# A change to a kernel

A Trainium2 kernel in raw Bass. Each change is traced through the code before it is run; then its result is given, and at the end why.

## The inputs

From the reference program:

~~~python
D_MODEL = 1024
BATCH = 1
SEQ = 256
DEPTH = 1
MIX_WIDTH = D_MODEL
FNET_WIDTH = MIX_WIDTH // 2
FNET_GROUPS = 4
FNET_GROUP_DIM = FNET_WIDTH // FNET_GROUPS
HEAD_DIM = 64
N_Q_HEADS = (MIX_WIDTH - FNET_WIDTH) // HEAD_DIM
N_KV_HEADS = 2
GQA_GROUP = N_Q_HEADS // N_KV_HEADS
ATTN_WIDTH = N_Q_HEADS * HEAD_DIM
KV_WIDTH = N_KV_HEADS * HEAD_DIM
IN_WIDTH = FNET_WIDTH + ATTN_WIDTH + 2 * KV_WIDTH
D_FF = 2752
GRID_W = 64
AXIS_DIM = HEAD_DIM // 2
ROPE_THETA = 10000.0
Q_BLOCK = 128
EPS = 1e-6
DEPTH_2 = 2
N_A = DEPTH_2 // 2
N_B = DEPTH_2 - N_A
CONV_W = 3
N_HEADS = 8
HEAD_DIM_2 = D_MODEL // N_HEADS
BLOCK = 256
TOPK = 3
Q_CHUNK = 32
ROT_DIM = HEAD_DIM_2 // 4
ROPE_THETA_2 = 500000.0
MEM_LEN = 256
MEM_HEADS = 4
MEM_HEAD_DIM = D_MODEL // MEM_HEADS
D_FF_2 = ((8 * D_MODEL + 3 * 256 - 1) // (3 * 256)) * 256
_drawn_inputs = setup_inputs
def setup_inputs(seed=0):
    out = dict(first_inputs(seed))
    for name, value in second_inputs(seed + 1).items():
        if name != "x":
            out[name + "_2"] = value
    return out
def setup_inputs(seed=0):
    import zlib
    import numpy as np
    out = dict(_drawn_inputs(seed))
    spreads = {}
    factors = {'fnet_b': 2.73,
     'q_norm': 8.0,
     'k_norm': 8.0,
     'norm_mem_2': 8.0,
     'norm_memkv_2': 8.0,
     'norm_ffn_2': 3.566,
     'norm_final_2': 2.799,
     'kv_norm_2': 8.0}
    for name, (base, spread) in spreads.items():
        noise = np.random.default_rng([zlib.crc32(name.encode()), seed]).standard_normal(out[name].shape)
        drawn = base * np.exp(spread * noise) if base else spread * noise
        out[name] = __import__('jax').numpy.asarray(drawn.astype(out[name].dtype))
    for name, factor in factors.items():
        out[name] = (out[name] * factor).astype(out[name].dtype)
    return out
~~~

## The kernel

This version passes the check below. Parts that the changes do not touch are left out, as marked.

~~~python
from contextlib import ExitStack
import numpy as np
import concourse.bass as bass
from concourse import mybir
F32 = mybir.dt.float32
F32R = mybir.dt.float32r
I32 = mybir.dt.int32
ALU = mybir.AluOpType
ACT = mybir.ActivationFunctionType
AX = mybir.AxisListType
P = 128
S = 256
D = 1024
KB = D // P
KP = KB // 2
NT = S // P
TILE = 16
RING = 3
FF = 22
WARM = 12
LAST = 2752 % P
EPS = 1e-6
GQ_DIM, MEM_DIM, MOBA_DIM = 64, 256, 128
GQ_HEADS = 10
MEM0 = [("v", 0), ("q", 0), ("q", 1), ("q", 2), ("q", 3), ("v", 1), ("v", 2), ("v", 3)]
MOBA = [("k", 0), ("k", 1), ("v", 0), ("q", 0), ("q", 1), ("k", 2), ("q", 2), ("v", 1), ("k", 3), ("q", 3), ("v", 2), ("v", 3),
        ("m", 0), ("m", 1)]
MEM1 = [("q", 0), ("q", 1), ("v", 0), ("k", 2), ("q", 2), ("k", 3), ("q", 3), ("v", 1), ("v", 2), ("v", 3)]
GQA = [("k", j) for j in range(KP)]
PARTS = {"gqa": GQA, "mem0": MEM0, "moba": MOBA, "mem1": MEM1}
STREAM = [
    ("gu0", FF), ("down0", FF // 2), ("w_in", 5), ("gqa", len(GQA)), ("w_out", KP),
    ("gu1", FF), ("down1", FF // 2), ("conv_in", 12), ("conv_out", KP),
    ("mem0", len(MEM0)), ("mem_o0", KP), ("gu2", FF), ("down2", FF // 2),
    ("moba", len(MOBA)), ("moba_o", KP), ("mem1", len(MEM1)), ("mem_o1", KP), ("gu3", FF), ("down3", FF // 2),
]
ADDS = ["down0", "w_out", "down1", "conv_out", "mem_o0", "down2", "moba_o", "mem_o1", "down3"]
ADD = {n: i for i, n in enumerate(ADDS)}
DOWNS = {n: i for i, n in enumerate(a for a in ADDS if a.startswith("down"))}
FIRST, COUNT = {}, {}
_t = 0
for _name, _n in STREAM:
    FIRST[_name], COUNT[_name] = _t, _n
    _t += _n
TILES = _t
DOWN_HALVES = [(d, i) for d in range(2) for i in range(FF // 2)]
A, B, C, DD = range(4)
PAIRS = [
    ("gu0", [A, B, C] * 7 + [A]), ("down0", [B, C, DD, A]),
    ("w_in", [B, C, A, B, A]), ("gqa", [A, B, A, B]), ("w_out", [A, B, A, B]),
    ("gu1", [A, C, B] * 7 + [A]), ("down1", [C, B, DD, A]),
    ("conv_in", [C, B, A] * 4), ("conv_out", [C, B, A, C]),
    ("mem0", [B, A, C, B] + [A, B] * 2), ("mem_o0", [A, B, A, B]),
    ("gu2", [A, C, B] * 7 + [A]), ("down2", [C, B, DD, A]),
    ("moba", [B, A, C, B, A] + [B, A] * 4 + [B]), ("moba_o", [A, B, A, B]),
    ("mem1", [A, C, B] + [A, B] * 3 + [A]), ("mem_o1", [B, A, B, A]),
    ("gu3", [B, C, A] * 7 + [B]), ("down3", [C, A, DD, B]),
]
NARROW = ("w_in", "moba")
PAIR, OUT, EMPTIED, REST, RESTS = {}, {}, {}, {}, []
_count, _emptied = {"drained": 0, "copied_out": 0}, {}
for _name, _pairs in PAIRS:
    for _j, _p in enumerate(_pairs):
        PAIR[_name, _j] = _p
        EMPTIED[_name, _j] = _emptied.get(_p)
        if _name in ADD:
            _emptied[_p] = ("added", KP * ADD[_name] + _j + 1)
            continue
        _by = "copied_out" if _name == "moba" and MOBA[_j][0] in "qv" else "drained"
        _count[_by] += 1
        OUT[_name, _j] = _emptied[_p] = (_by, _count[_by])
        if _name not in NARROW:
            REST[_name, _j] = len(RESTS)
            RESTS.append((_name, _j))
AHEAD = {"gqa": 1, "mem0": 4, "moba": 5, "mem1": 3}
O0, O1 = ("o", 0), ("o", 1)
PIECES = {
    "gqa": {0: ([(1, 0, 4)], [(1, 4, 6)]), 1: ([], [(1, 6, 8), (2, 0, 2)]), 2: ([], [(2, 2, 6)]), 3: ([], [(2, 6, 8), (3, 0, 3)]),
            4: ([], [(3, 3, 7)]), 5: ([], [(3, 7, 8), (O0, 0, 3)]), 6: ([], [(O0, 3, 6)]), 7: ([], [(O0, 6, 7), (O1, 0, 3)], [(O1, 3, 7)])},
    "mem0": {0: ([(4, 0, 4)], [(4, 4, 8), (5, 0, 4)]), 1: ([], [(5, 4, 8), (6, 0, 4)]), 2: ([], [(6, 4, 8), (7, 0, 5)]),
             3: ([(7, 5, 8)], [(O0, 0, 6)], [(O1, 0, 6)])},
    "moba": {0: ([(5, 0, 8)], [(6, 0, 8)]), 1: ([], [(7, 0, 8)]), 2: ([], [(8, 0, 8)]), 3: ([], [(9, 0, 8), (10, 0, 6)]),
             4: ([], [(10, 6, 8), (11, 0, 5)]), 5: ([], [(11, 5, 8), (12, 0, 5)]), 6: ([], [(12, 5, 8), (13, 0, 4)]),
             7: ([], [(13, 4, 8), (O0, 0, 3)], [(O0, 3, 7)])},
    "mem1": {0: ([(3, 0, 8), (4, 0, 8), (5, 0, 2)], [(5, 2, 8), (6, 0, 8)]), 1: ([], [(7, 0, 8), (8, 0, 3)]),
             2: ([], [(8, 3, 8), (9, 0, 4)]), 3: ([(9, 4, 8)], [(O0, 0, 6)], [(O1, 0, 6)])},
}
OUTPUT = {"gqa": "w_out", "mem0": "mem_o0", "moba": "moba_o", "mem1": "mem_o1"}
BEGUN = {OUTPUT[kind]: {j[1]: k1 for steps in units.values() for step in steps for j, _, k1 in step if j in (O0, O1)}
         for kind, units in PIECES.items()}
ROPES = [p for p in MOBA if p[0] in "qk"]
VECTORS = [("ffn1_norm", KB), ("mix_norm", KB), ("ffn2_norm", KB), ("final_norm", KB), ("norm_mix0", KB),
           ("norm_mix1", KB), ("norm_mem0", KB), ("norm_mem1", KB), ("norm_memkv0", KB), ("norm_memkv1", KB),
           ("norm_ffn0", KB), ("norm_ffn1", KB), ("norm_final", KB), ("kv_norm", KB), ("conv_w", 3 * KB),
           ("fnet_b", 4), ("q_norm", 1), ("k_norm", 1)]
CONSTS = [("head_ones", 2), ("ident", P), ("axial_cos", S), ("axial_sin", S), ("causal", P), ("inv_freq", 1)]
FOURIER = [("dft_feature", 2 * P), ("dft_cos", NT * S), ("dft_sin", NT * S)]
def columns(table):
    at, out = 0, {}
    for name, n in table:
        out[name] = (at, at + n)
        at += n
    return out, at
VCOL, NV = columns(VECTORS)
CCOL, NC = columns(CONSTS)
FCOL, NF = columns(FOURIER)
SUMS = ["x0", "mem", "mix", "ffn2", "mix0", "mem0", "ffn0", "mix1", "mem1", "ffn1", "final"]
SUM = {n: i for i, n in enumerate(SUMS)}
FOLDED = [n for n in SUMS if n not in ("mix0", "final")]
FOLD = {n: i for i, n in enumerate(FOLDED)}
DIAGS = ["x0", "mem", "mix", "ffn2", "mix0", "mix0 first", "ffn0", "mix1", "ffn1", "final"]
DIAG = {n: i + 1 for i, n in enumerate(DIAGS)}
OPERANDS = ["x0", "memkv0", "mix", "ffn2", "mix0", "mem0", "ffn0", "memkv1", "kv", "mix1", "mem1", "ffn1"]
OPERAND = {n: i for i, n in enumerate(OPERANDS)}
GQ_UNITS = [(b, half) for b in range(4) for half in range(2)]
UNITS = {"gqa": 8, "mem0": 4, "moba": 8, "mem1": 4}
UNIT0 = {"gqa": 0, "mem0": 8, "moba": 12, "mem1": 20}
SCALE = {"gqa": GQ_DIM ** -0.5, "mem0": MEM_DIM ** -0.5, "moba": MOBA_DIM ** -0.5, "mem1": MEM_DIM ** -0.5}
TWO_PI = 2 * np.pi
# ... lines 120 to 122 left out
TURN = (_C1, _C2, _C3, float(TWO_PI - _C1 - _C2 - _C3))
ROUND = 1.5 * 2 ** 23
HALVES_SWAPPED = [(i + 16) % 32 for i in range(32)]
PI_BELOW = 3.1415925
ROOT_GUESS = float(0x5F3759DF)
ROOT_STEPS = 3
def program(nc, weights, x_t, mem_t, vectors, consts, fourier, fnet_w, positions, out_t):
    ctx = ExitStack()
    with ctx:
        def sb(name, shape, dt=F32):
            return ctx.enter_context(nc.sbuf_tensor(name, shape, dt))
        def sem(name):
            return ctx.enter_context(nc.semaphore(name))
# ... lines 136 to 143 left out
        k_t = sb("k_t", [P, KB, S])
        v_s = sb("v_s", [P, NT, D])
# ... lines 146 to 162 left out
        col_x = sb("col_x", [P, NT])
        col_m = sb("col_m", [P, NT])
# ... lines 165 to 172 left out
        mem = k_t[:]
# ... lines 174 to 177 left out
        bank = ctx.enter_context(nc.psum_tensor("bank", [P, 8, 2 * S], F32))
# ... lines 179 to 181 left out
        def pair_banks(name, j):
            return bank[:, 2 * PAIR[name, j]:2 * PAIR[name, j] + 2, :]
        def v(name, i=0):
            if name == "gain2":
                return gain2[:, i:i + 1]
            a = VCOL[name][0] + i
            return vec[:, a:a + 1]
        def c(name):
            a, b = CCOL[name]
            return con[:, a:b]
        def both(t, n=2, rows=P):
            return t.rearrange("p (o s) -> p o s", o=1).to_broadcast([rows, n, S])
        def rows_of(tile, k0, k1):
            return tile.rearrange("p (m k) c -> p m k c", m=2)[:, :, k0:k1, :]
        def pair(b):
            return slice(2 * b, 2 * b + 2)
# ... lines 198 to 205 left out
        tile_done = sem("tile_done")
        rest_copied, drained, copied_out = sem("rest_copied"), sem("drained"), sem("copied_out")
# ... lines 208 to 211 left out
        squared, folded, summed = sem("squared"), sem("folded"), sem("summed")
        factor, spread, spread_taken = sem("factor"), sem("spread"), sem("spread_taken")
        linked = sem("linked")
        trig_ready, trig_done = sem("trig_ready"), sem("trig_done")
# ... lines 216 to 228 left out
        EMPTIES = {"added": added, "drained": drained, "copied_out": copied_out}
        def out_of(engine, name, j):
            by, count = OUT[name, j]
            engine.wait_ge(EMPTIES[by], count)
        CONST_DMAS = 2 * 16
        FOURIER_DMAS = 4 * 16
        def landings(t):
            n = 0
            for u in range(t % RING, t + 1, RING):
                halves = any(FIRST[d] <= u < FIRST[d] + COUNT[d] for d in DOWNS)
                n += 0 if u < RING else 2 if halves else 1
            return 16 * n
        def plan(kind):
            units = []
            for n in range(UNITS[kind]):
                if kind == "gqa":
                    b, half = GQ_UNITS[n]
                    rows = slice(half * GQ_DIM, (half + 1) * GQ_DIM)
                    units.append(dict(q=[q_t[rows, b, :]], k=[gk_t[rows, :]], v=[v_s[:, :, 0:P]],
                                      rows=rows, blocks=(4 + b, 5 + b), causal=False))
                elif kind == "moba":
                    units.append(dict(q=[q_t[:, n, :]], k=[k_t[:, n, :]], v=[v_s[:, :, n * P:(n + 1) * P]],
                                      rows=slice(0, P), blocks=(n, n + 1), causal=True, v_tile=MOBA.index(("v", n // 2))))
                else:
                    parts = PARTS[kind]
                    units.append(dict(q=[q_t[:, 2 * n + i, :] for i in range(2)],
                                      k=[k_t[:, 2 * n + i, :] for i in range(2)],
                                      v=[v_s[:, :, (2 * n + i) * P:(2 * n + i + 1) * P] for i in range(2)],
                                      rows=slice(0, P), blocks=(2 * n, 2 * n + 2), causal=False,
                                      qk_tile=max(parts.index(p) for p in (("q", n), ("k", n)) if p in parts),
                                      v_tile=parts.index(("v", n))))
            return units
        def ended(kind, n, i):
            return [piece[0] for piece in PIECES[kind][n][i] if piece[-1] == KB]
        block = ctx.enter_context(nc.Block())
        @block.sync
        def _(sp):
            for b in range(KP):
                sp.dma_start(rows_of(raw[0][:], 2 * b, 2 * b + 2), rows_of(weights[0], 2 * b, 2 * b + 2)).then_inc(start_landed[b], 16)
            for i in range(2 * (RING - 1)):
                t, a, b = 1 + i // 2, i % 2 * KB // 2, (i % 2 + 1) * KB // 2
                sp.dma_start(rows_of(raw[t][:], a, b), rows_of(weights[t], a, b)).then_inc(start_landed[KP + i], 16)
            sp.dma_start(con[:], consts).then_inc(const_landed, 16)
            sp.dma_start(pos, positions).then_inc(const_landed, 16)
            def tiles(t0, t1):
                for t in range(t0, t1):
                    sp.wait_ge(weight_lo, t - RING + 1)
                    sp.dma_start(raw[t % RING][:], weights[t]).then_inc(landed[t % RING], 16)
            def down_tiles(n):
                t0 = FIRST[f"down{n}"]
                for i in range(FF // 2):
                    slot = (t0 + i) % RING
                    sp.wait_ge(weight_lo, t0 + i - RING + 1)
                    for half, (d, u) in enumerate(DOWN_HALVES[2 * i:2 * i + 2]):
                        sp.dma_start(raw[slot][:, 8 * half:8 * half + 8, :].rearrange("p (k m) c -> p k m c", k=2),
                                     weights[t0 + u].rearrange("p (k m) c -> p k m c", k=2)[:, :, 4 * d:4 * d + 4, :]
                                     ).then_inc(landed[slot], 16)
            tiles(RING, 2 * RING)
            sp.dma_start(mem, mem_t).then_inc(mem_landed, 16)
            tiles(2 * RING, 4 * RING)
            for name, dst in (("dft_feature", v_s[:, 0, 256:512]), ("dft_cos", v_s[:, 0, 512:1024]),
                              ("dft_sin", v_s[:, 1, 512:1024])):
                a, b = FCOL[name]
                sp.dma_start(dst, fourier[:, a:b]).then_inc(fourier_landed, 16)
            sp.dma_start(f_w, fnet_w).then_inc(fourier_landed, 16)
            tiles(4 * RING, FIRST["down0"])
            down_tiles(0)
            tiles(FIRST["w_in"], FIRST["down1"])
            down_tiles(1)
            tiles(FIRST["conv_in"], FIRST["gu2"] + 4)
            sp.wait_ge(a_scores, UNIT0["mem0"] + UNITS["mem0"])
            sp.dma_start(mem, mem_t).then_inc(mem_landed, 16)
            tiles(FIRST["gu2"] + 4, FIRST["down2"])
            down_tiles(2)
            tiles(FIRST["moba"], FIRST["down3"])
# ... lines 304 to 313 left out
            def conv():
                pool.wait_ge(spread_taken, SUM["mix0"] + 1)
                for p in range(KP):
                    for k in (2 * p, 2 * p + 1):
                        pool.tensor_scalar(x[:, k, :], x[:, k, :], v("final_norm", k), None, ALU.mult).then_inc(x_scaled, 1)
                    pool.wait_ge(x_scaled, 3 * p + 2)
                    pool.tensor_tensor(x[:, pair(p), :], x[:, pair(p), :], both(r_1[:]), ALU.mult).then_inc(x_scaled, 1)
                    pool.wait_ge(tap_whole, 2 * (p + 1))
                    pool.tensor_tensor(tap_s, tap_s, both(r_x[:]), ALU.mult).then_inc(tap_scaled, 1)
# ... lines 323 to 331 left out
        def _(pe):
            def with_hi(out, hi, a, first):
                return pe.matmul(out, hi, a.rearrange("p a s -> p (a s)"), start=first, stop=False, skip_group_check=True)
            def with_rest(out, lo, a, last):
                return pe.matmul(out[:, S:2 * S], lo, a[:, 0, :], start=False, stop=last, skip_group_check=True)
# ... lines 337 to 385 left out
            def operand(name):
                return lambda k: [(split_done, KP * OPERAND[name] + k // 2 + 1)] if k % 2 == 0 else []
            def emptied(name, j):
                if EMPTIED[name, j]:
                    by, count = EMPTIED[name, j]
                    pe.wait_ge(EMPTIES[by], count)
            def banks_for(name, j, fresh=True):
                if fresh:
                    emptied(name, j)
                return pair_banks(name, j)
# ... lines 396 to 414 left out
            def spread_diagonal(count, half, at=stat):
                pe.wait_ge(factor, count)
                for t in range(NT):
                    mm = pe.matmul(at[:, half, t * P:(t + 1) * P], ones[:], diag[:, t, :], start=True, stop=True)
                mm.then_inc(spread, 1)
            def spread_factor(name):
                spread_diagonal(DIAG[name], 1, acc[0] if name == "final" else stat)
            def norm(name, start=False):
                if start:
                    return {1: {7: lambda: sums(name)}, 2: {5: lambda: spread_factor(name)}}
                if name not in DIAG:
                    return {1: {1: lambda: sums(name)}}
                return {1: {1: lambda: sums(name)}, 2: {1: lambda: spread_factor(name)}}
# ... lines 428 to 458 left out
                def pass_begins(d):
                    if d:
                        pe.wait_ge(spread_taken, SUM[norm_name] + 1)
                    emptied(name, 2 * d)
                    emptied(name, 2 * d + 1)
# ... lines 464 to 483 left out
            def residual(name, ready, b0=0, b1=KP, ks=None):
                for b in range(b0, b1):
                    k0, k1 = ks or (BEGUN.get(name, {}).get(b, 0), KB)
                    square_tile(FIRST[name] + b, banks_for(name, b, k0 == 0), h, ready=ready if b < 2 else None, ks=(k0, k1),
                                cuts=(6,) if b == 0 and k0 < 6 < k1 else ())
            def part(kind, j, ks=(0, KB), **more):
                what = PARTS[kind][j][0]
                t, out = FIRST[kind] + j, banks_for(kind, j, ks[0] == 0)
                if kind == "moba":
                    src = h[:, KB:2 * KB] if what == "q" else mn if what == "m" else xn
                else:
                    src = xn if what == "q" else mn
                if what == "v":
                    value_tile(t, out, src, ks=ks, beside=more.get("beside", {}), narrow=kind in NARROW)
                else:
                    square_tile(t, out, src, ks=ks, narrow=kind in NARROW, **more)
            def attention(kind, ready):
                u0, units = UNIT0[kind], plan(kind)
                def pieces(n, i):
                    for j, k0, k1 in PIECES[kind][n][i]:
                        if j in (O0, O1):
                            residual(OUTPUT[kind], ready, j[1], j[1] + 1, (k0, k1))
                        else:
                            part(kind, j, ks=(k0, k1))
                def scores(*ns):
                    for n in ns:
                        u, a = u0 + n, units[n]
                        if u >= 2:
                            pe.wait_ge(a_exp, u - 1)
                        if "qk_tile" in a:
                            out_of(pe, kind, a["qk_tile"])
                        if kind == "moba":
                            pe.wait_ge(head_turned, ROPES.index(("q", n // 2)) + 1)
                        if kind == "gqa":
                            pe.wait_ge(qk_done, 2 if n < 4 else 3)
                    for t in range(NT):
                        keys = (t + 1) * P if units[ns[0]]["causal"] else S
                        for i in range(len(units[ns[0]]["q"])):
                            for n in ns:
                                a = units[n]
                                mm = pe.matmul(acc[(u0 + n) % 2][:, t, 0:keys], a["q"][i][:, t * P:(t + 1) * P],
                                               a["k"][i][:, 0:keys], start=i == 0, stop=i == len(a["q"]) - 1)
                    mm.then_inc(a_scores, len(ns))
                for j in range(AHEAD[kind]):
                    if PAIR[kind, j] == C:
                        out_of(pe, kind, j)
                paired = kind == "gqa"
                if paired:
                    scores(0, 1)
                else:
                    scores(0)
                    scores(1)
                for n, a in enumerate(units):
                    u = u0 + n
                    pieces(n, 0)
# ... lines 539 to 545 left out
                    mm.then_inc(a_turned, 1)
                    if n + 2 < len(units) and not paired:
                        scores(n + 2)
                    elif n + 2 < len(units) and n % 2 == 0:
                        scores(n + 2, n + 3)
                    pieces(n, 1)
                    if "v_tile" in a:
                        out_of(pe, kind, a["v_tile"])
                    pe.wait_ge(a_turned_copied, u + 1)
                    if u:
# ... lines 556 to 573 left out
            def head_sums():
                pe.wait_ge(qk_squared, 3)
                for t in range(NT):
                    for b in range(GQ_HEADS // 2):
                        at = GQ_HEADS * t + 2 * b
                        mm = pe.matmul(stat[:, 0, at:at + 2], qk_sq[b][:, t * P:(t + 1) * P], c("head_ones"),
                                       start=True, stop=True)
                mm.then_inc(qk_sum, 1)
            def head_factors():
                pe.wait_ge(qk_root, 1)
                for i in range(GQ_HEADS):
                    b, rows = i // 2, slice(i % 2 * GQ_DIM, (i % 2 + 1) * GQ_DIM)
                    for t in range(NT):
                        at = GQ_HEADS * t + i
                        mm = pe.matmul(acc[(b + 1) // 2][rows, (b + 1) % 2, t * P:(t + 1) * P],
                                       root[:, 1, at:at + 1].to_broadcast([P, GQ_DIM]), c("ident"), start=True, stop=True)
                    if i in (1, 5, 9):
                        mm.then_inc(qk_spread, 1)
            def feature_sums(g):
                out_of(pe, "w_in", 3 + g // 2)
                if g:
                    pe.wait_ge(f_feat_copied, g)
                for n in range(NT):
                    mm = pe.matmul(feat[:, n, :], work[:, g, n * P:(n + 1) * P], dft_feature, start=True, stop=True)
                mm.then_inc(f_feat, 1)
            for j in range(5):
                square_tile(FIRST["w_in"] + j, banks_for("w_in", j), xn, ready=operand("mix") if j == 0 else None, narrow=True,
                            beside={**norm("mix"), 3: {5: head_sums}, 4: {4: head_factors}}.get(j, {}))
# ... lines 602 to 634 left out
            def memory_attention(layer):
                kind = f"mem{layer}"
                first = PARTS[kind].index(("q", 0))
                for j in range(AHEAD[kind]):
                    part(kind, j, **(dict(ready=operand(kind)) if j == first else {}), beside=norm(kind).get(j - first, {}))
                attention(kind, lambda k: [(a_split, UNIT0[kind] + k // 2 + 1)])
            memory_attention(0)
            gate_up(2, "ffn0")
            down(2, "ffn0")
            for j in range(AHEAD["moba"]):
                part("moba", j, **({0: dict(ready=operand("kv")), 3: dict(ready=operand("mix1"))}.get(j, {})),
                     beside=norm("mix1").get(j, {}))
            attention("moba", lambda k: [(a_split, UNIT0["moba"] + k + 1)])
            memory_attention(1)
# ... lines 649 to 653 left out
        def _(act):
# ... lines 655 to 657 left out
            act.wait_ge(ones_set, 2)
            act.activation(small[:, 0, 0, :], ones[:, 0:NT], ACT.Copy)
            def split(t):
                if t >= TILES:
                    return
                act.wait_ge(landed[t % RING], landings(t))
                act.wait_ge(tile_done, t - RING + 1)
                act.activation(wt[t % RING][:, 0], raw[t % RING][:], ACT.Copy).then_inc(weight_hi, 1)
            def after(t):
                split(t + RING)
            def rest(name, j, col=None, factors=0):
                i, src = REST[name, j], pair_banks(name, j)[:, :, S:2 * S]
                act.wait_ge(tile_done, FIRST[name] + j + 1)
                if i >= 3:
                    out_of(act, *RESTS[i - 3])
                if col is None:
                    act.activation(rest_s[i % 3][:], src, ACT.Copy).then_inc(rest_copied, 1)
                else:
                    act.wait_ge(factor, factors)
                    for n in range(NT):
                        e = act.activation(rest_s[i % 3][:, n, :], src[:, n, :], ACT.Copy, scale=col[:, n:n + 1])
                    e.then_inc(rest_copied, 1)
            def rest_part(kind, j):
                what, i = PARTS[kind][j]
                if kind == "moba":
                    src = pair_banks(kind, j)
                    if what == "q":
                        act.wait_ge(tile_done, FIRST[kind] + j + 1)
                        act.activation(q_t[:, pair(i), :], src[:, :, 0:S], ACT.Copy).then_inc(copied_out, 1)
                    elif what == "v":
                        act.wait_ge(tile_done, FIRST[kind] + j + 1)
                        act.wait_ge(factor, DIAG["mix1"])
                        for n in range(NT):
                            e = act.activation(v_s[:, n, 2 * P * i:2 * P * (i + 1)], src[:, n, 0:S], ACT.Copy, scale=col_x[:, n:n + 1])
                        e.then_inc(copied_out, 1)
                elif what != "v":
                    rest(kind, j)
                else:
                    rest(kind, j, col_m, DIAG["mem"])
            def round_pair(b, src, gain, dst):
                for k in range(2 * b, 2 * b + 2):
                    e = act.activation(dst[:, k, 0, :], src[:, k, :], ACT.Copy, scale=v(gain, k))
                e.then_inc(rounded, 1)
            def square_pair(b, src):
                act.activation(work[:, pair(b), :], src[:, pair(b), :], ACT.Square).then_inc(squared, 1)
            def stream_pair(b, write, gain, name):
                act.wait_ge(added, KP * ADD[write] + b + 1)
                if gain:
                    round_pair(b, x, gain, xn)
                if b == 0:
                    act.wait_ge(summed, SUM[name])
                square_pair(b, x)
            def stream(write, gain, name):
                for b in range(KP):
                    stream_pair(b, write, gain, name)
                    if b < KP - 1:
                        after(FIRST[write] + b)
            def gate_up(n):
                phase = f"gu{n}"
                t0 = FIRST[phase]
                for j in range(FF):
                    rows = LAST if n < 2 and j == FF - 1 else P
                    if j == 0:
                        rest(phase, 0)
# ... lines 722 to 727 left out
                    gate = gu_s[j % 3][0:rows, 0, :]
                    out_of(act, phase, j)
                    act.activation(gate, gate, ACT.Silu).then_inc(gated, 1)
                    act.wait_ge(whole, FF * n + j + 1)
                    act.activation(h[0:rows, j, 0, :], gate, ACT.Copy).then_inc(h_rounded, 1)
                    if n == 0 and j == 3:
                        act.wait_ge(mem_landed, 16)
                        act.wait_ge(summed, SUM["mem"])
                        for b in range(KP):
                            square_pair(b, mem)
# ... lines 738 to 755 left out
            def attention(kind):
                u0, units = UNIT0[kind], plan(kind)
                def exponentials(n):
                    u, a = u0 + n, units[n]
                    act.wait_ge(a_max, u + 1)
                    if u >= 2:
                        act.wait_ge(a_turned, u - 1)
                    for t in range(NT):
                        keys = (t + 1) * P if a["causal"] else S
                        scale = SCALE[kind] if kind == "gqa" else q_scale[:, 0, t:t + 1]
                        e = act.activation(probs[u % 2][:, t, 0:keys], acc[u % 2][:, t, 0:keys], ACT.Exp, scale=scale,
                                           bias=small[:, u % 2, 1, t:t + 1], accum_out=small[:, u % 2, 2, t:t + 1])
                    e.then_inc(a_exp, 1)
                def pieces(n, i):
                    for j in ended(kind, n, i):
                        rest_part(kind, j)
                        if i == 0 or j != ended(kind, n, i)[-1]:
                            after(FIRST[kind] + j)
                def later(n):
                    for j in ended(kind, n, 1)[-1:]:
                        after(FIRST[kind] + j)
# ... lines 777 to 779 left out
                for n, a in enumerate(units):
# ... lines 781 to 786 left out
                    if a["causal"]:
                        act.activation(probs_t[u % 2][:, 0, :], acc[2][:, 0, :], ACT.Copy)
                        act.activation(probs_t[u % 2][:, 1, P:S], acc[2][:, 1, P:S], ACT.Copy).then_inc(a_turned_copied, 1)
                    else:
                        act.activation(probs_t[u % 2], acc[2], ACT.Copy).then_inc(a_turned_copied, 1)
                    if n:
                        later(n - 1)
# ... lines 794 to 798 left out
                    b0, b1 = a["blocks"]
                    act.activation(h[a["rows"], b0:b1, 0, :], acc[3][a["rows"], 0:b1 - b0, :], ACT.Copy).then_inc(a_rounded, 1)
                later(len(units) - 1)
            def start(i, tile, k0, k1, whole_tile):
                act.wait_ge(start_landed[i], 16)
                act.activation(rows_of(wt[tile][:, 0], k0, k1), rows_of(raw[tile][:], k0, k1),
                               ACT.Copy).then_inc(weight_hi if whole_tile else start_hi, 1)
            act.wait_ge(vec_landed, 16)
            for b in range(KP):
# ... lines 808 to 818 left out
            def memory_operand(gain):
                for b in range(KP):
                    round_pair(b, mem, gain, mn)
            down(0, "mix_norm", "mix", lambda: memory_operand("norm_memkv0"))
            for j in range(3):
# ... lines 824 to 826 left out
                dst = (work[:, 4, :], work[:, 5:7, :], scratch[:, 6:8, :])[j]
                act.activation(dst, src, ACT.Square).then_inc(qk_squared, 1)
            def features_copied(g):
                act.wait_ge(f_feat, g + 1)
                if g >= 2:
                    act.wait_ge(f_seq, g - 1)
                act.activation(probs[g % 2], feat, ACT.Copy).then_inc(f_feat_copied, 1)
            after(FIRST["w_in"] + 3)
            features_copied(0)
            act.wait_ge(v_turned, 1)
            act.activation(v_s[:, :, 0:P], acc[3][:, 0, :].rearrange("p (t d) -> p t d", t=NT), ACT.Copy).then_inc(v_copied, 1)
            for g in range(4):
                act.wait_ge(f_seq, g + 1)
                if g >= 2:
                    act.wait_ge(f_out, g - 1)
                act.activation(probs_t[g % 2][:, 0, :], seq[:, 0, :], ACT.Copy).then_inc(f_seq_copied, 1)
                if g < 3:
                    features_copied(g + 1)
# ... lines 845 to 853 left out
            def trig():
                act.wait_ge(trig_ready, 1)
                act.activation(m_sin[:], scratch[0:32, 6, :], ACT.Sin).then_inc(trig_done, 1)
                act.activation(m_cos[:], scratch[0:32, 7, :], ACT.Sin).then_inc(trig_done, 1)
            down(1, "gain2", "mix0", trig)
            for p in range(KP):
                for m in range(2):
# ... lines 861 to 864 left out
                    if p and m == 0:
                        act.wait_ge(y_split, p)
                    act.activation(tap_s[:, m, :], z_s[:, m, 2:S + 2], ACT.Copy, scale=v("conv_w", 2 * KB + k)).then_inc(tap_begun, 1)
                rest("conv_in", 3 * p + 2)
                after(FIRST["conv_in"] + 3 * p + 2)
                act.wait_ge(y_whole, p + 1)
                act.activation(h[:, pair(p), 0, :], tap_s, ACT.Copy).then_inc(y_rounded, 1)
            stream("conv_out", "norm_mem0", "mem0")
            after(FIRST["mem0"] - 1)
            def ahead(kind):
                for j in range(AHEAD[kind]):
                    rest_part(kind, j)
                    if j < AHEAD[kind] - 1:
                        after(FIRST[kind] + j)
# ... lines 879 to 883 left out
            def second_memory_operand():
                act.wait_ge(mem_landed, 32)
                memory_operand("norm_memkv1")
# ... lines 887 to 908 left out
        def _(dve):
            links = [0]
            def link(e):
                links[0] += 1
                e.then_inc(linked, 1)
                dve.wait_ge(linked, links[0])
            def split(t):
                if t >= TILES:
                    return
                dve.wait_ge(weight_hi, t + 1)
                dve.tensor_tensor(wt[t % RING][:, 1], raw[t % RING][:], wt[t % RING][:, 0].bitcast(F32),
                                  ALU.subtract).then_inc(weight_lo, 1)
            def after(t):
                split(t + RING - 1)
            def rest_pair(name, b, src, gain, dst):
                dve.wait_ge(rounded, KP * OPERAND[name] + b + 1)
                for k in range(2 * b, 2 * b + 2):
                    e = dve.scalar_tensor_tensor(dst[:, k, 1, :], src[:, k, :], v(gain, k), dst[:, k, 0, :].bitcast(F32),
                                                 ALU.mult, ALU.subtract)
                e.then_inc(split_done, 1)
            def add(out, home, scale):
                link(dve.scalar_tensor_tensor(home, out[:, :, S:2 * S], scale, home, ALU.mult, ALU.add))
                return dve.scalar_tensor_tensor(home, out[:, :, 0:S], scale, home, ALU.mult, ALU.add)
            def add_pair(write, b, scale):
                if write in DOWNS:
                    dve.wait_ge(acc_done, KP * DOWNS[write] + b + 1)
                else:
                    dve.wait_ge(tile_done, FIRST[write] + b + 1)
                add(pair_banks(write, b), x[:, pair(b), :], scale).then_inc(added, 1)
            def add_final_banks(write, scale, told=None):
                out = pair_banks(write, KP - 1)
                dve.wait_ge(acc_done, KP * DOWNS[write] + KP)
                e = add(out[:, 0:1], x[:, KB - 2:KB - 1, :], scale)
                if told:
                    e.then_inc(told, 1)
                dve.wait_ge(tile_done, FIRST[write] + FF // 2)
                add(out[:, 1:2], x[:, KB - 1:KB, :], scale).then_inc(added, 1)
            def stream(write, gain, name):
                for b in range(KP + 1):
                    if b < KP:
                        if write == "conv_out":
                            dve.wait_ge(x_scaled, 3 * (b + 1))
                        add_pair(write, b, 1.0)
                    if b:
                        rest_pair(name, b - 1, x, gain, xn)
                    if b < KP - 1:
                        after(FIRST[write] + b)
            def inverse_root(n, done=None):
                m, y, t = (root[:, i, 0:n] for i in range(3))
                link(dve.tensor_scalar(y.bitcast(I32), m.bitcast(I32), 1, None, ALU.logical_shift_right))
                link(dve.tensor_scalar(y.bitcast(I32), y.bitcast(I32), -1.0, ROOT_GUESS, ALU.mult, ALU.add))
                for step in range(ROOT_STEPS):
                    link(dve.tensor_tensor(t, y, y, ALU.mult))
                    link(dve.scalar_tensor_tensor(t, t, -0.5, m, ALU.mult, ALU.mult))
                    e = dve.scalar_tensor_tensor(y, t, 1.5, y, ALU.add, ALU.mult)
                    if done is not None and step == ROOT_STEPS - 1:
                        e.then_inc(done, 1)
                    else:
                        link(e)
            def on_diagonal(col):
                for t in range(NT):
                    e = dve.tensor_scalar(diag[:, t, :], c("ident"), col[:, t:t + 1], None, ALU.mult)
                e.then_inc(factor, 1)
            def factors(name, col, at=stat):
                dve.wait_ge(summed, SUM[name] + 1)
                link(dve.tensor_scalar(root[:, 0, 0:NT], at[:, 0, 0:NT], 1.0 / D, EPS, ALU.mult, ALU.add))
                inverse_root(NT)
                if name == "final":
                    on_diagonal(root[:, 1, 0:NT])
                elif name in DIAG:
                    link(dve.tensor_copy(col[:], root[:, 1, 0:NT]))
                    on_diagonal(col)
                else:
                    dve.tensor_copy(col[:], root[:, 1, 0:NT]).then_inc(spread_taken, 1)
                    dve.wait_ge(spread_taken, SUM[name] + 1)
            def spread_to(name, r):
                dve.wait_ge(spread, DIAG[name])
                dve.tensor_copy(r[:], stat[:, 1, :]).then_inc(spread_taken, 1)
                dve.wait_ge(spread_taken, SUM[name] + 1)
            def whole_of(name, j, dst, told=None):
                i = REST[name, j]
                dve.wait_ge(rest_copied, i + 1)
                e = dve.tensor_tensor(dst, pair_banks(name, j)[:, :, 0:S], rest_s[i % 3][:], ALU.add)
                if told is None:
                    link(e)
                else:
                    e.then_inc(told, 1)
            def scaled(name, j, dst, r):
                if name in NARROW:
                    dve.wait_ge(tile_done, FIRST[name] + j + 1)
                    dve.tensor_tensor(dst, pair_banks(name, j)[:, :, 0:S], both(r), ALU.mult).then_inc(drained, 1)
                    return
                whole_of(name, j, dst)
                dve.tensor_tensor(dst, dst, both(r), ALU.mult).then_inc(drained, 1)
            def gate_up(n, name):
                phase = f"gu{n}"
                t0 = FIRST[phase]
                def scaled_halves(j):
                    i = REST[phase, j]
                    dve.wait_ge(rest_copied, i + 1)
                    sum_s = rest_s[i % 3][:, 0, :]
                    link(dve.tensor_tensor(sum_s, pair_banks(phase, j)[:, 0, 0:S], sum_s, ALU.add))
                    for m in range(2):
                        r = slice(m * LAST, (m + 1) * LAST)
                        e = dve.tensor_tensor(gu_s[j % 3][0:LAST, m, :], sum_s[r, :], r_x[r, :], ALU.mult)
                    e.then_inc(drained, 1)
                def multiplied(j, rows=P):
                    gate, up = (gu_s[j % 3][0:rows, i, :] for i in range(2))
                    dve.wait_ge(gated, FF * n + j + 1)
                    dve.tensor_tensor(gate, gate, up, ALU.mult).then_inc(whole, 1)
                def rest(j, rows=P):
                    dve.wait_ge(h_rounded, FF * n + j + 1)
                    dve.tensor_tensor(h[0:rows, j, 1, :], gu_s[j % 3][0:rows, 0, :], h[0:rows, j, 0, :].bitcast(F32),
                                      ALU.subtract).then_inc(h_split, 1)
# ... lines 1023 to 1038 left out
                rest(FF - 1, LAST if n < 2 else P)
            def down(n, gain, name, scale, between={}):
                write = f"down{n}"
                t0 = FIRST[write]
# ... lines 1043 to 1056 left out
            def part(kind, j):
# ... lines 1058 to 1061 left out
                if what == "v":
                    col, src, at = col_m if of_memory else col_x, pair_banks(kind, j), REST[kind, j]
                    dve.wait_ge(rest_copied, at + 1)
                    for n in range(NT):
                        e = dve.scalar_tensor_tensor(v_s[:, n, 2 * P * i:2 * P * (i + 1)], src[:, n, 0:S], col[:, n:n + 1],
                                                     rest_s[at % 3][:, n, :], ALU.mult, ALU.add)
                    e.then_inc(drained, 1)
                elif what == "q":
                    whole_of(kind, j, q_t[:, pair(i), :], drained)
                else:
                    scaled(kind, j, k_t[:, pair(i), :], (r_m if of_memory else r_x)[:])
            def query_factors(kind):
                for i, sign in enumerate((1.0, -1.0)):
                    e = dve.tensor_scalar(q_scale[:, i, :], col_x[:], sign * SCALE[kind], None, ALU.mult)
                link(e)
            def turn(what, j):
                head, partner = (q_t if what == "q" else k_t)[0:32, pair(j), :], work[0:32, 4:6, :]
                out_of(dve, "moba", MOBA.index((what, j)))
                if ROPES.index((what, j)):
                    dve.wait_ge(head_turned, ROPES.index((what, j)))
                link(dve.stream_shuffle(partner, head, HALVES_SWAPPED))
                dve.tensor_tensor(head, head, both(m_cos[:], 2, 32), ALU.mult)
                link(dve.tensor_tensor(partner, partner, both(m_sin[:], 2, 32), ALU.mult))
                dve.tensor_tensor(head, head, partner, ALU.add).then_inc(head_turned, 1)
# ... lines 1086 to 1104 left out
                def normalise(n):
                    u, a = u0 + n, units[n]
                    dve.wait_ge(a_exp, u + 1)
                    link(dve.reciprocal(small[:, u % 2, 3, :], small[:, u % 2, 2, :]))
                    for t in range(NT):
                        keys = (t + 1) * P if a["causal"] else S
                        pr = probs[u % 2][:, t, 0:keys]
                        e = dve.tensor_scalar(pr, pr, small[:, u % 2, 3, t:t + 1], None, ALU.mult)
                    e.then_inc(a_probs, 1)
                def rest(n):
                    u, a = u0 + n, units[n]
                    b0, b1 = a["blocks"]
                    dve.wait_ge(a_rounded, u + 1)
                    dve.tensor_tensor(h[a["rows"], b0:b1, 1, :], acc[3][a["rows"], 0:b1 - b0, :],
                                      h[a["rows"], b0:b1, 0, :].bitcast(F32), ALU.subtract).then_inc(a_split, 1)
                def pieces(n, i):
                    for j in ended(kind, n, i):
                        part(kind, j)
                        if kind == "moba" and MOBA[j] in ROPES:
                            turn(*MOBA[j])
                        if i == 0 or j != ended(kind, n, i)[-1]:
                            after(FIRST[kind] + j)
                def later(n):
                    for j in ended(kind, n, 1)[-1:]:
                        after(FIRST[kind] + j)
# ... lines 1130 to 1146 left out
            def start(tile, k0, k1, sem_hi, count, sem_lo):
                dve.wait_ge(sem_hi, count)
                dve.tensor_tensor(rows_of(wt[tile][:, 1], k0, k1), rows_of(raw[tile][:], k0, k1),
                                  rows_of(wt[tile][:, 0], k0, k1).bitcast(F32), ALU.subtract).then_inc(sem_lo, 1)
# ... lines 1151 to 1162 left out
            def memory_rest(name, gain):
                for b in range(KP):
                    rest_pair(name, b, mem, gain, mn)
            def memory_factors():
                factors("mem", col_m)
            def memory_spread():
                memory_rest("memkv0", "norm_memkv0")
                spread_to("mem", r_m)
# ... lines 1171 to 1174 left out
            def head_group(g):
                return q_t[:, 5:6, :] if g == 0 else q_t[:, 2 * g - 2:2 * g, :]
            def head_norm(g):
                inv = acc[0][:, 1:2, :] if g == 0 else acc[g]
                dve.wait_ge(qk_spread, g + 1)
                dve.scalar_tensor_tensor(head_group(g), head_group(g), v("q_norm" if g else "k_norm"), inv,
                                         ALU.mult, ALU.mult).then_inc(qk_normed, 1)
            def head_rope(g):
                part_t, n = head_group(g), 1 if g == 0 else 2
                partner = work[:, 4:4 + n, :]
                dve.wait_ge(qk_normed, g + 1)
                if g:
                    dve.wait_ge(qk_done, g)
                link(dve.stream_shuffle(partner, part_t, HALVES_SWAPPED))
                dve.tensor_tensor(part_t, part_t, both(c("axial_cos"), n), ALU.mult)
                link(dve.tensor_tensor(partner, partner, both(c("axial_sin"), n), ALU.mult))
                dve.tensor_tensor(part_t, part_t, partner, ALU.add).then_inc(qk_done, 1)
            def group_rest(g):
                dve.wait_ge(f_rounded, g + 1)
                dve.scalar_tensor_tensor(h[:, g, 1, :], acc[3][:, 1, :], v("fnet_b", g), h[:, g, 0, :].bitcast(F32),
                                         ALU.add, ALU.subtract).then_inc(f_split, 1)
            def heads_in(j):
                if j:
                    scaled("w_in", j, q_t[:, 2 * j - 2:2 * j, :] if j < 3 else work[:, 2 * j - 6:2 * j - 4, :], r_x[:])
                    return
                src = pair_banks("w_in", 0)
                dve.wait_ge(tile_done, FIRST["w_in"] + 1)
                dve.tensor_tensor(gk_t, src[:, 0, 0:S], r_x[:], ALU.mult)
                dve.tensor_tensor(gv_t, src[:, 1, 0:S], r_x[:], ALU.mult).then_inc(drained, 1)
            heads_in(0)
            after(FIRST["w_in"] + 1)
# ... lines 1206 to 1229 left out
            def trig():
                turn, red, quarter = scratch[0:32, 5, :], scratch[0:32, 6, :], scratch[0:32, 7, :]
                freq = con[0:32, CCOL["inv_freq"][0]:CCOL["inv_freq"][1]]
                link(dve.tensor_copy(turn, pos))
                link(dve.tensor_scalar(red, turn, freq, None, ALU.mult))
                link(dve.tensor_scalar(turn, red, 1.0 / TWO_PI, ROUND, ALU.mult, ALU.add))
                link(dve.tensor_scalar(turn, turn, ROUND, None, ALU.subtract))
                for piece in TURN:
                    link(dve.scalar_tensor_tensor(red, turn, -piece, red, ALU.mult, ALU.add))
                link(dve.scalar_tensor_tensor(quarter, red, -1.0, red, ALU.mult, ALU.max))
                link(dve.tensor_scalar(red, red, -PI_BELOW, PI_BELOW, ALU.max, ALU.min))
                dve.tensor_scalar(quarter, quarter, -1.0, float(np.pi / 2), ALU.mult, ALU.add).then_inc(trig_ready, 1)
# ... lines 1242 to 1251 left out
            after(FIRST["conv_in"])
            dve.wait_ge(spread, DIAG["mix0"])
            link(dve.tensor_copy(r_x[:], stat[:, 1, :]))
            on_diagonal(col_1)
            link(dve.tensor_tensor(r_2[:], r_x[:], r_x[:], ALU.mult))
            dve.wait_ge(pads_set, 1)
            for p in range(KP):
# ... lines 1259 to 1272 left out
                if p == 0:
                    dve.wait_ge(spread, DIAG["mix0 first"])
                    dve.tensor_copy(r_1[:], stat[:, 0, :]).then_inc(spread_taken, 1)
                j = 3 * p + 2
# ... lines 1277 to 1305 left out
            def second_memory_rest():
                memory_rest("memkv1", "norm_memkv1")
# ... lines 1308 to 1311 left out
            def query_operand(b):
                rest_pair("mix1", b, x, "norm_mix1", h[:, KB:2 * KB])
# ... lines 1314 to 1338 left out
            factors("final", col_x, acc[0])
            dve.wait_ge(spread, DIAG["final"])
            dve.wait_ge(out_gained, 1)
            for b in range(KP):
                dve.tensor_tensor(work[:, pair(b), :], q_t[:, pair(b), :], both(acc[0][:, 1, :]), ALU.mult).then_inc(out_ready, 1)
def column_blocks(w):
    n = w.shape[1] // (2 * P)
    return w.reshape(KB, P, n, 2, P).transpose(2, 1, 3, 0, 4).reshape(n, P, TILE, P)
def row_blocks(w):
    n = w.shape[0] // (2 * P)
    return w.reshape(n, 2, P, KB, P).transpose(0, 2, 1, 3, 4).reshape(n, P, TILE, P)
def gate_up_blocks(gate, up):
    whole = gate.shape[1] // P * P
    both = np.stack([a[:, :whole].reshape(D, -1, P) for a in (gate, up)], axis=2).reshape(D, 2 * whole)
    both = np.concatenate([both, gate[:, whole:], up[:, whole:]], axis=1)
    return column_blocks(np.pad(both, ((0, 0), (0, 2 * FF * P - both.shape[1]))))
def down_blocks(w):
    return row_blocks(np.pad(w, ((0, FF * P - w.shape[0]), (0, 0))))
def feature_major(a):
    return np.ascontiguousarray(a.T.reshape(KB, P, a.shape[0]).transpose(1, 0, 2))
def constants():
    def dft(n):
        a = 2 * np.pi * (np.outer(np.arange(n), np.arange(n)) % n) / n
        return np.cos(a), np.sin(a)
# ... lines 1363 to 1380 left out
def kernel(**inputs):
# ... lines 1382 to 1387 left out
    w_in = np.concatenate([k, val, q[:, head_cols], f], axis=1)
# ... lines 1389 to 1411 left out
    for kind, parts in PARTS.items():
# ... lines 1413 to 1432 left out
    args = [nc.dram_tensor(n, t.shape, mybir.dt.from_np(t.dtype), kind="ExternalInput").ap() for n, t in arrays.items()]
    args.append(nc.dram_tensor("out_t", (P, KB, S), F32, kind="ExternalOutput").ap())
# ... lines 1435 to 1439 left out
~~~

## The check

Each version is built for the chip and then run in the instruction-level simulator with its race detector on. The run must end, and the outputs must be finite and agree with the reference within bounds. A version can fail by a data race, a semaphore race, a deadlock, NaN or inf, wrong values, a read of memory that it has not written, or a refusal by the build. The simulator fills memory that was never written with NaN and refuses most reads of bytes that still belong to an earlier tile. The race detector takes semaphore waits and drains, with what follows from them, as order. Queue order serves between TensorE's matmuls and transposes, except in the row-tile case below; on another engine it does not order a compute instruction's write after an earlier compute instruction's read, whatever the distance. It also counts as data races, when nothing orders them, two engines on one PSUM bank and 32-partition quadrant, reads included; two matmuls from different row tiles of one tiling mode into one bank and quadrant; and two Pool instructions in which different Q7 cores both read or both write the same 16 partitions, the cores being counted from each operand's start partition. A wait on an engine's compute instruction covers its earlier compute instructions. Most reads of SBUF or PSUM bytes last written under another tensor's name are refused, padding included.

## Change 1, to the kernel above

~~~diff
--- before.py
+++ after.py
@@ -56,7 +56,7 @@
     ("mem1", [A, C, B] + [A, B] * 3 + [A]), ("mem_o1", [B, A, B, A]),
     ("gu3", [B, C, A] * 7 + [B]), ("down3", [C, A, DD, B]),
 ]
-NARROW = ("w_in", "moba")
+NARROW = ("w_in", "moba", "mem0", "mem1")
 PAIR, OUT, EMPTIED, REST, RESTS = {}, {}, {}, {}, []
 _count, _emptied = {"drained": 0, "copied_out": 0}, {}
 for _name, _pairs in PAIRS:
@@ -66,7 +66,7 @@
         if _name in ADD:
             _emptied[_p] = ("added", KP * ADD[_name] + _j + 1)
             continue
-        _by = "copied_out" if _name == "moba" and MOBA[_j][0] in "qv" else "drained"
+        _by = "copied_out" if _name in ("moba", "mem0", "mem1") and PARTS[_name][_j][0] in "qv" else "drained"
         _count[_by] += 1
         OUT[_name, _j] = _emptied[_p] = (_by, _count[_by])
         if _name not in NARROW:
@@ -679,16 +679,17 @@
                     e.then_inc(rest_copied, 1)
             def rest_part(kind, j):
                 what, i = PARTS[kind][j]
-                if kind == "moba":
+                if kind in NARROW:
                     src = pair_banks(kind, j)
+                    col, factors = (col_x, DIAG["mix1"]) if kind == "moba" else (col_m, DIAG["mem"])
                     if what == "q":
                         act.wait_ge(tile_done, FIRST[kind] + j + 1)
                         act.activation(q_t[:, pair(i), :], src[:, :, 0:S], ACT.Copy).then_inc(copied_out, 1)
                     elif what == "v":
                         act.wait_ge(tile_done, FIRST[kind] + j + 1)
-                        act.wait_ge(factor, DIAG["mix1"])
+                        act.wait_ge(factor, factors)
                         for n in range(NT):
-                            e = act.activation(v_s[:, n, 2 * P * i:2 * P * (i + 1)], src[:, n, 0:S], ACT.Copy, scale=col_x[:, n:n + 1])
+                            e = act.activation(v_s[:, n, 2 * P * i:2 * P * (i + 1)], src[:, n, 0:S], ACT.Copy, scale=col[:, n:n + 1])
                         e.then_inc(copied_out, 1)
                 elif what != "v":
                     rest(kind, j)
~~~

### Trace

1. The diff, hunk by hunk.
 - `NARROW` gains "mem0" and "mem1". This alters `REST`/`RESTS`, the `narrow=` argument on PE, and `scaled` on DVE.
 - `_by` becomes "copied_out" for q and v of mem0 and mem1. This renumbers `OUT`/`EMPTIED` for the `drained` and `copied_out` semaphores.
 - ACT `rest_part` now takes q and v of mem0/mem1 straight from columns 0:S of the bank pair into `q_t` and `v_s`, with `col_m` and `DIAG["mem"]` for v.

2. Counts. mem0 has 8 tiles, all q or v, so `copied_out` runs 1..8. moba adds 4 q and 4 v, giving 9..16. mem1 adds q0,q1,v0,q2,q3,v1,v2,v3, giving 17..24. ACT calls `rest_part` by rising j: four ahead for mem0, then tiles 4..7 through `ended`. One increment is made per call, so counts and increments agree. mem1's `drained` tiles are k2 (j=3) and k3 (j=5), both through `scaled`, one increment each.

3. `REST` ring. mem tiles leave `RESTS`. gu2 tile 0 follows conv_in's tiles, and gu3 tile 0 follows gu2's. `rest` waits `out_of(act, *RESTS[i - 3])` and DVE waits `rest_copied` at i+1. Both index the same table, so no slot of `rest_s` is skipped.

4. Could DVE still look up `REST` for mem? Its printed `part` has `at = ... REST[kind, j]` for v and `whole_of(kind, j, q_t..., drained)` for q. Reached with mem0, either is a missing key. moba q and v already lack `REST` keys and are copied by ACT, so the left-out lines 1058 to 1061 must turn such parts away. Whether they test "moba", `NARROW` or `OUT` is not printed. This stays open.

5. ACT v operands. `act.wait_ge(factor, factors)` uses `DIAG["mem"]` = 2. DVE writes `col_m` under `link`, then `on_diagonal` increments `factor`, so value 2 implies `col_m` is written. The source is PSUM fp32, the scale a [P,1] SBUF pointer and the output SBUF: legal for ScalarE. The local name `factors` shadows nothing used there.

6. Writers of `q_t` and `v_s` change from DVE to ACT. ACT waits `tile_done` for the tile. PE issued that tile after the previous attention's score and value matmuls, so those reads are covered. For mem1, DVE's last `turn` on `q_t` was awaited by PE through `head_turned`. Any conv use of `q_t` lies in left-out lines.

7. Does anything wait for the k tiles now? Formerly `out_of(pe, kind, qk_tile)` on a q tile used `drained`, which also covered earlier k tiles. Now it is `copied_out`. mem0's k come from gqa on pairs A,B,A,B. w_out reuses A,B and waits for tiles 2 and 3 by `emptied`, so all four are covered. mem1's k0,k1 are moba tiles 12 (A) and 13 (B), and moba_o's first two tiles wait for them.

8. mem1 k2 is tile 3, pair A; q2 is tile 4. `scores(2)` follows `pieces(0, 0)`, which ends with (5,0,2). Tile 5 is on A, so its fresh `emptied` waits for tile 3's drain: closed.

9. mem1 k3 is tile 5, pair A; q3 is tile 6. `scores(3)` comes in n=1 after an empty `pieces(1, 0)`, and tile 7, the next on A, comes later. `emptied` therefore gives no cover. Before `scores(3)` stand the transposes of unit 1, which need DVE's `normalise(1)` and its `a_probs`. If DVE runs `pieces(0, 1)`, holding `part` of tile 5, before `normalise(1)`, that wait covers k3. PE's own order is turn 0, pieces(0,1), turn 1; DVE's loop and the PE wait are left out (attention).

10. Banks. mem0 pairs B,A,C,B: tile 3 waits `copied_out` 1. Pair C (tile 2, q1) is awaited by `out_of(pe, ...)` in the AHEAD loop before the scores, and mem1 tile 1 likewise. ACT alone reads these banks, after `tile_done`. The k tiles are read by DVE after `tile_done`, and the ACT branch does nothing for k. No bank pairing is new.

11. Deadlock? ACT's new waits are `tile_done` and an old `factor` value, fewer than before. DVE loses waits on `rest_copied`. No cycle appears.

12. Values. `narrow` reaches `square_tile` and `value_tile`, left out. Readers take only 0:S, as for moba, whose `kv_norm` is also scaled by 8. Three products in one S-wide group would keep the precision, but the code for it is not printed.

13. Weighing. No printed line fails. The riskiest new access is PE's read of k3 in `k_t`, resting on the `a_probs` order of step 9. The missing key of step 4 is the other risk and would stop the build. The forecast is a pass.

Verdict before the run: it passes the check (chance of passing: 70 in 100).

### Result

The version failed with a data race.

~~~text
RaceCondition: Single-core race (core 0)
READ(k_t) without proper synchronization with prior op WRITE(k_t) which is DVE instruction #1043, but this READ is only synchronized with DVE instructions through #1042.
Prior Instruction I-12958 : DVE TensorTensor wait:S[tile_done]>=164 out=[dt.float32@k_t_set+1536:[[2048, 128], [1, 512]]] in=[dt.float32@bank_set:[[4096, 128], [512, 2], [1, 256]], dt.float32@r_m_set:[[256, 128], [0, 2], [1, 256]]] op=AluOpType.mult  update:S[drained]++1
Current Instruction I-7552 :  PE Matmult wait:S[copied_out]>=21 out=[dt.float32@bank_set+2560:[[4096, 128], [1, 256]]] in=[dt.float32@k_t_set+1536:[[2048, 128], [1, 256]], dt.float32@q_t_set+1536:[[2048, 128], [1, 128]]] start_tensor_calc=True stop_tensor_calc=False tile_size=(128, 128) tile_position=(0, 0) 
~~~

## Trying a fix

Step 9 found it. PE's `copied_out`>=21 is q3's count; `k_t`+1536 is block 6, k3, written by DVE #1043, which updates `drained`, while PE is synchronised through #1042 only. `scores` must also wait for the k tile's own count; k2 gets the same wait.

~~~diff
--- before.py
+++ after.py
@@ -513,4 +513,6 @@
                         if "qk_tile" in a:
                             out_of(pe, kind, a["qk_tile"])
+                            if ("k", n) in PARTS[kind]:
+                                out_of(pe, kind, PARTS[kind].index(("k", n)))
                         if kind == "moba":
                             pe.wait_ge(head_turned, ROPES.index(("q", n // 2)) + 1)
~~~

For mem1 units 2 and 3, PE now waits for both ACT's q copy and DVE's `drained` count of the k tile. Before the change the q tile's later `drained` count already implied that one, so no deadlock should follow. mem0 has no k tile and stays as it was. The remaining risk is a fault hidden behind this race, or the values of the narrow products, whose code is not printed. A pass is likely. Chance of passing: 84 in 100.

The patched version passed the check.

The run confirms that with k3's own wait the change passes, values included; the patched version was not run on a chip. The patch cures the fault: PE now waits for the `drained` count that k3's write signals. The k2 wait repeats an order that step 8 already found through `emptied`, so it adds none. Nothing of the change is given up, and the printed code shows no other place to mend.

## Why change 1 failed

The rule, from the checker's terms and the Trainium skill's overview, is that engines are ordered only by semaphores, so a count on one engine's semaphore says nothing of another engine's write unless a chain of waits leads back to that write. Before the change q and k both counted on DVE's `drained`, and `qk_tile=max(...)`, the later tile, covered the earlier. The own wait of ACT's q3 copy is only for `tile_done`, and the message shows that no other wait ordered k3's write before PE's read. A chip would be exposed too: PE may multiply old `k_t` contents. That is not run.

The trace in hindsight. Step 9 reached the exact place, then let a conditional stand in for an order: "If DVE runs `pieces(0, 1)`, holding `part` of tile 5, before `normalise(1)`". The message refutes that cover. Likely #1042 belongs to work placed before `part`, but the message does not say.

The printed code already showed `max` over two tiles whose `OUT` entries now name different semaphores, and no printed wait of `scores(3)` named k3's `drained` count. Step 13 was therefore false in "No printed line fails", and ranked a lost explicit wait as merely a risk.

Step 4's missing key is not a second fault: the patched version leaves that code as it is and passes. The counts in steps 2, 5 and 7, and the cover found for k2 in step 8, recount correctly.

To carry over. When a change moves some of a group's results to another engine and semaphore, check every wait that picks the latest member by `max`: one wait surely covers the group while all members are signalled by the same in-order engine; otherwise each of the engines needs a wait that covers its latest member, or a chain of waits, as `emptied` gives k2.
